# A change to a kernel

A Trainium2 kernel in Tile. Each change is traced through the code before it is run; then its result is given, and at the end why.

## The inputs

From the reference program:

~~~python
D_MODEL = 2048
BATCH = 1
SEQ = 1024
DEPTH = 1
D_MIX = D_MODEL
POOL_WIDTH = D_MIX // 2
N_POOL_GROUPS = 4
POOL_GROUP_WIDTH = POOL_WIDTH // N_POOL_GROUPS
POOL_WINDOWS = (2, 4, 8, 16)
ATTN_WIDTH = D_MIX - POOL_WIDTH
HEAD_DIM = 128
N_HEADS = ATTN_WIDTH // HEAD_DIM
N_KV_HEADS = 2
HEAD_GROUP = N_HEADS // N_KV_HEADS
IDX_HEADS = 16
IDX_DIM = 64
TOPK_MAX = 256
ATTN_BLOCK = 128
N_BUCKETS = 32
MAX_DISTANCE = 128
N_GROUPS = 4
EXPERTS_PER_GROUP = 8
N_EXPERTS = N_GROUPS * EXPERTS_PER_GROUP
TOPK_EXPERTS = 2
D_EXPERT = D_MODEL // 4
MOE_BLOCK = 128
EPS = 1e-6
NEG_INF = -1e30
P_IN = (POOL_WIDTH + N_HEADS * HEAD_DIM + 2 * N_KV_HEADS * HEAD_DIM
        + IDX_HEADS * IDX_DIM + IDX_DIM + IDX_HEADS)
kernel_name = "hybrid_pool_dsa_hmoe_block"
_drawn_inputs = setup_inputs
def setup_inputs(seed: int = 0) -> dict:
    key = jax.random.key(seed)
    ks = jax.random.split(key, 20)
    f32 = jnp.float32
    nrm = lambda k, shape, sc: jax.random.normal(k, shape, f32) * sc
    return {
        "x": nrm(ks[0], (BATCH, SEQ, D_MODEL), 1.0),
        "c": nrm(ks[1], (BATCH, D_MODEL), 1.0),
        "w_ada": nrm(ks[2], (DEPTH, D_MODEL, 6 * D_MODEL), 0.5 * D_MODEL ** -0.5),
        "b_ada": nrm(ks[3], (DEPTH, 6 * D_MODEL), 0.02),
        "g_mix": 1.0 + nrm(ks[4], (DEPTH, D_MODEL), 0.05),
        "w_in": nrm(ks[5], (DEPTH, D_MODEL, P_IN), D_MODEL ** -0.5),
        "w_pool": nrm(ks[6], (DEPTH, N_POOL_GROUPS, POOL_GROUP_WIDTH, POOL_GROUP_WIDTH), POOL_GROUP_WIDTH ** -0.5),
        "pool_scale": 1.0 + nrm(ks[7], (DEPTH, POOL_WIDTH), 0.1),
        "rel_bias": nrm(ks[8], (N_BUCKETS, N_HEADS), 0.5),
        "w_out": nrm(ks[9], (DEPTH, D_MIX, D_MODEL), D_MIX ** -0.5),
        "g_ffn": 1.0 + nrm(ks[10], (DEPTH, D_MODEL), 0.05),
        "w_group": nrm(ks[11], (DEPTH, D_MODEL, N_GROUPS), D_MODEL ** -0.5),
        "b_group": nrm(ks[12], (DEPTH, N_GROUPS), 0.01),
        "w_router": nrm(ks[13], (DEPTH, D_MODEL, N_EXPERTS), D_MODEL ** -0.5),
        "b_router": nrm(ks[14], (DEPTH, N_EXPERTS), 0.01),
        "w_gate": nrm(ks[15], (DEPTH, N_EXPERTS, D_MODEL, D_EXPERT), D_MODEL ** -0.5),
        "w_up": nrm(ks[16], (DEPTH, N_EXPERTS, D_MODEL, D_EXPERT), D_MODEL ** -0.5),
        "w_down": nrm(ks[17], (DEPTH, N_EXPERTS, D_EXPERT, D_MODEL), D_EXPERT ** -0.5),
        "g_final": 1.0 + nrm(ks[18], (D_MODEL,), 0.05),
    }
def setup_inputs(seed=0):
    import zlib
    import numpy as np
    out = dict(_drawn_inputs(seed))
    spreads = {}
    factors = {'g_mix': 3.957, 'rel_bias': 4.409, 'g_ffn': 3.101, 'b_group': 8.0, 'b_router': 8.0}
    for name, (base, spread) in spreads.items():
        noise = np.random.default_rng([zlib.crc32(name.encode()), seed]).standard_normal(out[name].shape)
        drawn = base * np.exp(spread * noise) if base else spread * noise
        out[name] = __import__('jax').numpy.asarray(drawn.astype(out[name].dtype))
    for name, factor in factors.items():
        out[name] = (out[name] * factor).astype(out[name].dtype)
    return out
~~~

## The kernel

This version passes the check below. Parts that the changes do not touch are left out, as marked.

~~~python
import math
from collections import deque
from contextlib import ExitStack
import concourse.bass as bass
import concourse.tile as tile
from concourse import mybir
from concourse._compat import with_exitstack
F32 = mybir.dt.float32
F32R = mybir.dt.float32r
BF16 = mybir.dt.bfloat16
I32 = mybir.dt.int32
AF = mybir.ActivationFunctionType
OP = mybir.AluOpType
AX = mybir.AxisListType
PSUM = bass.MemoryType.PSUM
DRAM = bass.MemoryType.DRAM
P = 128
D = 2048
KT = D // P
S = 1024
HT = 512
NB = S // P
# ... lines 23 to 28 left out
NE = 32
# ... lines 30 to 34 left out
C_U, C_Q, C_K, C_V, C_QI, C_KI = 0, 1024, 2048, 2304, 2560, 3584
# ... lines 36 to 62 left out
def hybrid_block(ctx, tc, x, c, w_ada, b_ada, g_mix, w_in, w_pool, pool_scale, rel_bias, w_out,
# ... lines 64 to 67 left out
    w_ada, b_ada, g_mix, w_in = w_ada[0], b_ada[0], g_mix[0], w_in[0]
    w_pool, pool_scale, w_out, g_ffn = w_pool[0], pool_scale[0], w_out[0], g_ffn[0]
# ... lines 70 to 85 left out
    cst = ctx.enter_context(tc.tile_pool(name="cst", bufs=1))
    psum = ctx.enter_context(tc.tile_pool(name="psum", bufs=1, space=PSUM))
    last = tc.keep_in_program_order
    def mm_ps():
        return psum.tile([P, 512], F32, name="mm", bufs=4)
    def tr_ps():
        return psum.tile([P, 512], F32, name="tr", bufs=4)
    def split(hi, lo, src, pin=None):
        for i in (nc.scalar.copy(hi, src), nc.vector.tensor_sub(lo, src, hi.bitcast(F32))):
            if pin:
                pin(i)
# ... lines 97 to 102 left out
    ident = cst.tile([P, P], F32, name="ident")
    before = cst.tile([P, P], BF16, name="before")
    onesb = cst.tile([P, P], BF16, name="onesb")
# ... lines 106 to 111 left out
    def rstd(r, ss):
        n = r.shape[-1]
        nc.vector.tensor_scalar(r, ss, 1.0 / D, EPS, op0=OP.mult, op1=OP.add)
        y, z = [cst.tile([P, 4], F32, name=f"rs{i}", bufs=4)[:, :n] for i in range(2)]
        nc.scalar.sqrt(y, r)
        nc.vector.reciprocal(y, y)
        nc.vector.tensor_mul(z, y, y)
        nc.vector.tensor_mul(z, z, r)
        nc.vector.tensor_scalar(z, z, -0.5, 1.5, op0=OP.mult, op1=OP.add)
        nc.vector.tensor_mul(r, y, z)
# ... lines 122 to 127 left out
    a1 = cst.tile([P, KT], F32, name="a1")
    s1 = cst.tile([P, KT], F32, name="s1")
    psc = cst.tile([P, 8], F32, name="psc")
# ... lines 131 to 133 left out
    with ExitStack() as es:
        hp = {hf: es.enter_context(tc.tile_pool(name=f"hp{hf}", bufs=1)) for hf in (1, 0)}
        hTh, xnT = [[None, None] for _ in range(KT // 4)], [[None, None] for _ in range(KT // 2)]
        hTl = [[None, None] for _ in range(KT // 2)]
        for hf in (1, 0):
            for k in range(KT // 2):
                xnT[k][hf] = hp[hf].tile([P, 2, HT], F32, name="xnT", tag=f"ring{hf}", bufs=KT // 2)
        def hh(k, hf):
            return hTh[k // 4][hf][:, k % 4, :]
        def hl(k, hf):
            return hTl[k // 2][hf][:, k % 2, :]
        wst = es.enter_context(tc.tile_pool(name="wst", bufs=2))
        ev = es.enter_context(tc.tile_pool(name="ev", bufs=4))
        sm = es.enter_context(tc.tile_pool(name="sm", bufs=3))
        jp = wst.tile([P, P], I32, name="jp", tag="wraw")
        nc.gpsimd.iota(jp, pattern=[[1, P]], base=0, channel_multiplier=-1)
        nc.vector.tensor_scalar(ident, jp, 0.0, None, op0=OP.is_equal)
        nc.vector.tensor_scalar(before, jp, 0.0, None, op0=OP.is_gt)
        def evt():
            return ev.tile([P, 528], F32, name="ev")
        def load_w(col0, k0, nk, w):
            wt = max(w, P)
            raw = wst.tile([P, nk, wt], F32, name="wraw")
# ... lines 157 to 159 left out
            hi = wst.tile([P, nk, wt], F32R, name="whi")
# ... lines 161 to 177 left out
        def tick(rate, at, of, fill, cols=1):
# ... lines 179 to 182 left out
        def col(col0, rate, fill=(), bank=mm_ps, by_half=False, ps=None, width=P, pin=None):
# ... lines 184 to 186 left out
            for i in range(4):
# ... lines 188 to 190 left out
                hi, lo = w[c]
# ... lines 192 to 198 left out
        def key(g, fill=()):
            ps = col(C_K + g * P, RATE if fill else RATE2, fill, pin=last if fill else None)
            for hf in range(2):
                hi, lo = evt()[:, :HT].bitcast(F32R), evt()[:, :HT].bitcast(F32R)
                split(hi, lo, ps[hf])
                for i, t in enumerate((hi, lo)):
                    nc.sync.dma_start(kT_d[i][g * P:(g + 1) * P, hf * HT:(hf + 1) * HT], t.bitcast(F32))
        def pool_weights(pl, g):
            wp = evt()[:, :512].rearrange("p (k n) -> p k n", k=2)
# ... lines 208 to 210 left out
            split(wph, wpl, wp)
            return wph, wpl
        def pool_mix(pl, g, wp, ps, bank):
# ... lines 214 to 216 left out
            def parts(hf):
                us[hf] = []
                for i in range(2):
                    uh = pl.tile([P, HT], F32R, name=f"uh{i}")
                    ul = pl.tile([P, HT], F32R, name=f"ul{i}")
                    split(uh, ul, ps[i][hf])
                    us[hf].append((uh, ul))
            def mix(hf, i):
# ... lines 225 to 229 left out
                z = pl.tile([P, 16 + HT], F32, name=f"z{i}")
# ... lines 231 to 234 left out
                nc.scalar.mul(z[:, 16:], py, psc[:, m:m + 1])
                if hf == 0:
                    zs[i] = pl.tile([P, 16], F32, name=f"zh{i}")
                    nc.gpsimd.tensor_copy(zs[i], z[:, HT:])
                s0, d = z, 1
                while d < w:
                    sn = evt()
                    l0 = 16 - w + 2 * d
                    (nc.vector if g == 2 else nc.gpsimd).tensor_add(sn[:, l0:], s0[:, l0:], s0[:, l0 - d:16 + HT - d])
                    s0 = sn
                    d *= 2
                e = evt()[:, :HT]
                nc.vector.scalar_tensor_tensor(e, s0[:, 16:], 1.0 / w, z[:, 16:], op0=OP.mult, op1=OP.subtract)
                if hf == 0:
                    cn = sm.tile([P, 16], F32, name="cn")
# ... lines 250 to 255 left out
                nc.sync.dma_start(yT_d[m * P:(m + 1) * P, hf * HT:(hf + 1) * HT], e)
            return parts, mix
        def pair(g, bank, rate=0, fill=(), before=None):
# ... lines 259 to 263 left out
            for k in range(KT):
                if before:
                    before(k)
                if k % 4 == 0:
                    hi, lo = weights(C_U + g * 256, k, 4, 256)
                tick(rate, k, 16, fill, 2)
                for i in range(2):
                    ii = slice(i * P, (i + 1) * P)
                    for hf in range(2):
                        mm3(ps[i][hf], (hi[:, k % 4, ii], lo[:, k % 4, ii]), (hh(k, hf), hl(k, hf)),
                            k == 0, k == KT - 1, last if before else None)
# ... lines 275 to 277 left out
        def pool_fill(g, wp, ps, pl, bank, at=(1, 8, 11, 14, 22, 26)):
# ... lines 279 to 281 left out
        e0 = es.enter_context(ExitStack())
        st0 = e0.enter_context(tc.tile_pool(name="st0", bufs=1))
        ple = e0.enter_context(tc.tile_pool(name="ple", bufs=1, side="right", reuse_waits="tile"))
        bsc = st0.tile([P, KT], F32, name="bsc")
        bsh = st0.tile([P, KT], F32, name="bsh")
        gmx = st0.tile([P, KT], F32, name="gmx")
        unit = st0.tile([P, 32], F32, name="unit")
        nc.gpsimd.memset(unit, 0.0)
        nc.gpsimd.memset(unit[:, 0:1], 1.0)
# ... lines 291 to 341 stand in the diff
            nk, kc = cw // P, 1024 // cw
            pa = tr_ps()
            pre = 8 if k_ else 0
            n, n_mm = 0, KT - pre * 3 // 4
            for k0 in range(0, KT, 4):
                wts = []
                for k in range(k0, k0 + 4, kc):
                    wts.append(st0.tile([P, kc, cw], F32, name="wt", tag="wa", bufs=6))
                    nc.sync.dma_start(wts[-1], w_ada_v[:, k:k + kc, c0:c0 + cw])
                terms = [(cs[:, k0 + k:k0 + k + 1], wts[k // kc][:, k % kc, :]) for k in range(4)]
                if k0 < pre:
                    s0 = wts[0][:, 0, :]
                    nc.vector.tensor_scalar_mul(s0, s0, terms[0][0])
                    for c_, w_ in terms[1:]:
                        nc.vector.scalar_tensor_tensor(s0, w_, c_, s0, op0=OP.mult, op1=OP.add)
                    lhs = [(unit, s0)]
                else:
                    lhs = [(csz[:, k0 + k, :], t[1]) for k, t in enumerate(terms)]
                for l_, r_ in lhs:
                    q = n % 4
                    last(nc.tensor.matmul(pa[32 * q:32 * q + 32, :cw], l_, r_, start=(n < 4), stop=(n >= n_mm - 4)))
# ... lines 363 to 365 left out
            e = evt()
            nc.scalar.copy(e[:, :cw], pa[:, :cw])
            pc = tr_ps()
            for i in range(nk):
                nc.tensor.matmul(pc[:, i:i + 1], e[:, i * P:(i + 1) * P], ones[:, 0:1], start=True, stop=True)
            ks = slice(k_, k_ + nk)
            t1 = sm.tile([P, 4], F32, name="t1")
            nc.vector.tensor_add(t1[:, :nk], pc[:, :nk], bsc[:, ks])
            nc.vector.scalar_tensor_tensor(a1[:, ks], t1[:, :nk], 1.0, gmx[:, ks], op0=OP.add, op1=OP.mult)
            for k2 in range(k_ // 2, (k_ + nk) // 2):
                for hf in range(2):
                    xs = xnT[k2][hf]
# ... lines 378 to 388 stand in the diff
            for k0 in range(0, KT, 4):
                wt = []
                for i in range(0, 4, 2):
                    wt.append(st0.tile([P, 2, 512], F32, name="wt", tag="wa", bufs=6))
                    nc.sync.dma_start(wt[-1], w_ada_v[:, k0 + i:k0 + i + 2, c0:c0 + 512])
                for k in range(2):
                    nc.scalar.mul(wt[1][:, k, :], wt[1][:, k, :], cs[:, k0 + k + 2:k0 + k + 3])
                nc.gpsimd.tensor_add(wt[1][:, 0, :], wt[1][:, 0, :], wt[1][:, 1, :])
                for k in range(2):
                    if k0 + k == 0:
                        nc.vector.tensor_scalar_mul(sacc, wt[0][:, 0, :], cs[:, 0:1])
                    else:
                        nc.vector.scalar_tensor_tensor(sacc, wt[0][:, k, :], cs[:, k0 + k:k0 + k + 1], sacc,
                                                       op0=OP.mult, op1=OP.add)
                nc.vector.tensor_add(sacc, sacc, wt[1][:, 0, :])
            pc = bank()
            for i in range(4):
                nc.tensor.matmul(pc[:, i:i + 1], sacc[:, i * P:(i + 1) * P], ones[:, 0:1], start=True, stop=True)
            ks = slice(k4 * 4, k4 * 4 + 4)
            nc.vector.tensor_add(s1[:, ks], pc[:, :4], bsh[:, ks])
        def shifted(k):
            for hf in range(2):
                h = evt()[:, :HT]
                hi, lo, s_ = hh(k, hf), hl(k, hf), s1[:, k:k + 1]
                if hf or k % 3 == 2:
                    nc.gpsimd.tensor_add(h, hi.bitcast(F32), lo.bitcast(F32))
                    nc.scalar.activation(hi, h, AF.Identity, bias=s_)
                    nc.vector.scalar_tensor_tensor(lo, h, s_, hi.bitcast(F32), op0=OP.add, op1=OP.subtract)
                else:
                    nc.vector.scalar_tensor_tensor(h, hi.bitcast(F32), s_, lo.bitcast(F32), op0=OP.add, op1=OP.add)
                    split(hi, lo, h)
# ... lines 420 to 424 left out
        ps = pair(3, mm_ps, before=ahead)
        f = pool_fill(3, pool_weights(ple, 3), ps, ple, mm_ps, (0, 4, 6, 8, 12, 14))
        f = f[:4] + [(8 + i, lambda i=i: shift(i, mm_ps)) for i in range(2)] + f[4:]
        f += [(16 + i, lambda i=i: shift(i, mm_ps)) for i in range(2, 4)]
        ps = pair(2, tr_ps, fill=f)
        for k in range(KT):
            shifted(k)
        f = pool_fill(2, pool_weights(ple, 2), ps, ple, tr_ps)
        ps = col(C_KI, RATE, f, width=80)
        e0.close()
        p2 = keep.enter_context(tc.tile_pool(name="p2", bufs=1, side="right", reuse_waits="tile"))
        sc = [p2.tile([P, (b + 1) * P], F32, name=f"sc{b}") for b in range(NB)]
        ad = es.enter_context(tc.tile_pool(name="ad", bufs=1, reuse_waits="tile"))
        W = 256
        steps = [(r, n, k) for r in range(4) for n in range(D // W) for k in range(KT)]
        adw, adp, acc = {}, {}, {}
        def ada_load(i):
            r, n, k = steps[i]
            adw[i] = ad.tile([P, W], F32, name="adw", bufs=4)
            last(
                nc.sync.dma_start(adw[i], w_ada_v[:, k, (r + 2) * D + n * W:(r + 2) * D + (n + 1) * W]))
        def ada_mul(i):
            r, n, k = steps[i]
            if k == 0:
                acc[r, n] = ad.tile([P, W], F32, name="adacc", bufs=2)
                dst = acc[r, n]
            else:
                dst = adp[i] = ad.tile([P, W], F32, name="adp", bufs=2)
            last(nc.scalar.mul(dst, adw.pop(i), cs[:, k:k + 1]))
# ... lines 454 to 468 left out
        def topk(blocks, act):
# ... lines 470 to 478 left out
            def count(op=OP.is_ge, exact=False, src=None):
                for j, b in enumerate(blocks):
                    jk = (junk[0] if b in act and not exact else junk[1])[:, :n_[j]]
# ... lines 482 to 524 left out
            def mark(j, b):
                t, left = th.bitcast(F32)[:, j:j + 1], cn[:, j:j + 1]
                prev = 0.0
                for c0 in range(0, n_[j], 512):
# ... lines 529 to 533 left out
                    pv = p2.tile([P, 1], F32, name="tk_pv", bufs=2)
# ... lines 535 to 619 left out
        with ExitStack() as e1:
            pl = e1.enter_context(tc.tile_pool(name="pl", bufs=1, reuse_waits="tile"))
            def query(h, fill=()):
                ps = col(C_Q + h * P, RATE2, fill, tr_ps)
                for hf in range(2):
                    hi, lo = evt()[:, :HT].bitcast(F32R), evt()[:, :HT].bitcast(F32R)
# ... lines 626 to 633 left out
            def bucket():
                bk, rl = [pl.tile([P, 16 + HT], F32, name=n, tag=f"z{i}")[:32, :384] for i, n in enumerate(("bk", "rl"))]
# ... lines 636 to 647 left out
            def bias(h):
                pb = tr_ps()
                nc.tensor.matmul(pb[:, :384], rb[:, h:h + 1].to_broadcast([32, P]), t5[0], start=True, stop=True)
                e = evt()
                nc.scalar.copy(e[:, :384], pb[:, :384])
                nc.sync.dma_start(tb_d[h].rearrange("(q j) -> q j", j=384), e[:, :384])
            def value(hf):
                ps = [mm_ps() for _ in range(4)]
                for k0 in range(0, KT, 4):
                    hi, lo = weights(C_V, k0, 4, 256)
                    for t in range(4):
                        tick(RATE2, 0, 16, [])
                        for k in range(4):
                            mm3(ps[t][:, :256], (hh(k0 + k, hf)[:, t * P:(t + 1) * P], hl(k0 + k, hf)[:, t * P:(t + 1) * P]),
                                (hi[:, k, :], lo[:, k, :]), k0 + k == 0, k0 + k == KT - 1)
                for t in range(0, 4, 2):
                    hi, lo = evt()[:, :HT].bitcast(F32R), evt()[:, :HT].bitcast(F32R)
                    for i in range(2):
                        ii = slice(i * 256, (i + 1) * 256)
                        split(hi[:, ii], lo[:, ii], ps[t + i][:, :256])
                    r0 = hf * HT + t * P
                    for i, t_ in enumerate((hi, lo)):
# ... lines 670 to 675 left out
            for h in range(NH):
# ... lines 677 to 680 left out
                if h == 4:
                    wp = pool_weights(pl, 1)
                    f = pool_fill(1, wp, pair(1, mm_ps, RATE2), pl, tr_ps)
# ... lines 684 to 687 left out
            ps = [col(C_U, RATE2), [mm_ps(), mm_ps()]]
            parts, mix = pool_mix(pl, 0, wp, ps, tr_ps)
# ... lines 690 to 694 left out
    if dbg.get("stop") == "ip":
        later.drain()
        for b in range(NB):
# ... lines 698 to 701 left out
    def pool_of(es, name):
        return es.enter_context(tc.tile_pool(name=name, bufs=1, reuse_waits="tile"))
    wp0 = [pool_of(wo1, f"wo0_{i}") for i in range(4)]
    wp1 = wo1.enter_context(tc.tile_pool(name="wo1", bufs=1, reuse_waits="tile"))
    def out_chunk(k0, n4, pool):
        raw = wp1.tile([P, 2, 512], F32, name="oraw", bufs=2)
        nc.sync.dma_start(raw, w_out[k0 * P:(k0 + 2) * P, n4 * 512:(n4 + 1) * 512].rearrange("(k p) n -> p k n", p=P))
        hi = pool.tile([P, 2, 512], F32R, name="ohi", bufs=2)
        lo = pool.tile([P, 2, 512], F32R, name="olo", bufs=2)
        split(hi, lo, raw)
        return hi, lo
    def load_mix(hf, k, pool):
        src = yT_d if k < 8 else oT_d
        mf = wp1.tile([P, HT], F32, name="mf", bufs=2)
        nc.sync.dma_start(mf, src[(k % 8) * P:(k % 8 + 1) * P, hf * HT:(hf + 1) * HT])
        h = pool.tile([P, HT], F32R, name=f"mh{k}")
# ... lines 718 to 724 stand in the diff
        at = es.enter_context(tc.tile_pool(name="at", bufs=1, reuse_waits="tile"))
        kT = [[kv.tile([P, 2, HT], F32R, name=f"kT{hf}_{i}") for i in range(2)] for hf in range(2)]
        vv = [[(at if hf else kv).tile([P, 4, 256], F32R, name=f"vv{hf}_{i}") for i in range(2)] for hf in range(2)]
        qs = {}
        def load_kv(hf):
            cs_ = slice(hf * HT, (hf + 1) * HT)
            for i in range(2):
                nc.sync.dma_start(kT[hf][i].bitcast(F32), kT_d[i][:, cs_].rearrange("(g p) t -> p g t", p=P))
# ... lines 733 to 743 left out
        def probs(b, g):
# ... lines 745 to 748 left out
            for hh in range(4):
                h = g * 4 + hh
# ... lines 751 to 756 left out
                for c0 in range(0, n, 512):
                    w = min(512, n - c0)
                    ps = mm_ps()
# ... lines 760 to 767 left out
                nc.vector.tensor_reduce(st[:, 0:1], mx[:, :np_], axis=AX.X, op=OP.max, negate=True)
                nc.scalar.activation(L[:, :n], L[:, :n], AF.Exp, bias=st[:, 0:1], scale=1.0,
                                     accum_out=st[:, 1:2])
                nc.vector.reciprocal(st[:, 2:3], st[:, 1:2])
                if hh % 2:
                    nc.scalar.mul(L[:, :n], L[:, :n], st[:, 2:3])
# ... lines 774 to 777 left out
        def weigh(b, g, pr):
            po = tr_ps()
            for s_ in range(b + 1):
                pt = tr_ps()
                for hh in range(4):
                    nc.tensor.transpose(pt[:, hh * P:(hh + 1) * P], pr[hh][:, s_ * P:(s_ + 1) * P], ident)
                ph = lg.tile([P, 512], F32R, name="pTh", bufs=2)
                pl_ = lg.tile([P, 512], F32R, name="pTl", bufs=2)
                split(ph, pl_, pt)
# ... lines 787 to 789 left out
            nc.scalar.copy(oe, po)
# ... lines 791 to 798 left out
        def row_sum(i):
            r, n0 = i // 4, i % 4 * 512
            ro = at.tile([P, 512], F32, name="ro")
            nc.sync.dma_start(ro[0:1, :], b_ada[(r + 2) * D + n0:(r + 2) * D + n0 + 512].rearrange("(o n) -> o n", o=1))
            pa = tr_ps()
            last(nc.tensor.matmul(pa[:32, :], ones, accs.pop(i), start=True, stop=True))
# ... lines 805 to 809 left out
        for i, (b, g) in enumerate(order):
# ... lines 811 to 833 left out
        last(nc.sync.dma_start(t, bass.AP(tensor=src.tensor, offset=src.offset, ap=[[0, P], [1, src.shape[-1]]])))
# ... lines 835 to 842 left out
    with ExitStack() as es:
        wp2 = pool_of(es, "wo2")
        wp3 = [pool_of(es, f"wo3_{i}") for i in range(4)]
        wo = es.enter_context(tc.tile_pool(name="wo", bufs=1, reuse_waits="tile"))
# ... lines 847 to 852 left out
        slot = wo.tile([P, P], F32, name="slot")
        tokn = wo.tile([P, NB], F32, name="tokn")
        nc.gpsimd.iota(slot, pattern=[[1, P]], base=0, channel_multiplier=0, allow_small_or_imprecise_dtypes=True)
# ... lines 856 to 877 left out
        def columns(src):
            pt = tr_ps()
            for j in range(4):
                nc.tensor.transpose(pt[:, j * P:(j + 1) * P], src[:, j * P:(j + 1) * P], ident)
            hT = wo.tile([P, 4, P], F32, name="h2T", bufs=2)
            nc.scalar.copy(hT, pt.rearrange("p (a b) -> p a b", b=P))
            return hT
        def logits(po, hT, n4):
            for j in range(4):
                nc.tensor.matmul(po, hT[:, j, :], wr[:, n4 * 4 + j, :], start=(j == 0), stop=(j == 3))
        def rows_of(t, src):
            last(nc.sync.dma_start(t, src.rearrange("(k p) -> k p", p=P)))
        def const_logits():
            po = tr_ps()
# ... lines 892 to 895 left out
        def first_max(dst, val, n):
            m, tmp, m2 = small("m", 4), small(f"tmp{n}", 4, n), small("m2", 4)
            nc.vector.tensor_reduce(m, val, axis=AX.X, op=OP.max)
            nc.vector.tensor_tensor(tmp, val, bc(m[:, :, None], 4, n), op=OP.is_equal)
            nc.vector.tensor_tensor(tmp, tmp, bc(nm[:, None, NE - n:], 4, n), op=OP.mult)
            nc.vector.tensor_reduce(m2, tmp, axis=AX.X, op=OP.max)
            nc.vector.tensor_tensor(dst, tmp, bc(m2[:, :, None], 4, n), op=OP.is_equal)
            return m
        tb0 = wo.tile([P, 96], F32, name="tb0")
        abs_ = [wo.tile([P, 4, NE], BF16, name=f"ab{hf}") for hf in range(2)]
        def router(hf, st):
            ht = slice(hf * 4, hf * 4 + 4)
            ss, r = small("ss", 4), small("r", 4)
            nc.vector.tensor_reduce(ss, st["ssq"], axis=AX.X, op=OP.add)
            rstd(r, ss)
            st["r"] = r
            lg = st["lg"]
            nc.vector.tensor_tensor(lg, lg, bc(r[:, :, None], 4, 36), op=OP.mult)
# ... lines 914 to 920 left out
            nc.vector.tensor_tensor(ex, g4, bc(mg[:, :, None], 4, 4), op=OP.subtract)
            nc.scalar.activation(ex, ex, AF.Exp)
            nc.vector.tensor_scalar(o4, o4, 1.0, -NEG, op0=OP.subtract, op1=OP.mult)
# ... lines 924 to 928 left out
            nc.vector.tensor_reduce(sx, ex, axis=AX.X, op=OP.add)
            nc.vector.scalar_tensor_tensor(em, oh[:, 0, ht, :], GONE, em, op0=OP.mult, op1=OP.add)
# ... lines 931 to 934 left out
            nc.vector.scalar_tensor_tensor(g0, d2, 1.0, sx, op0=OP.add, op1=OP.mult)
            nc.vector.reciprocal(gt[:, 0, ht], g0)
            nc.vector.tensor_mul(gt[:, 1, ht], gt[:, 0, ht], d2)
        def tables(hf):
            ht = slice(hf * 4, hf * 4 + 4)
            ab = abs_[hf]
            nc.vector.tensor_add(ab, oh[:, 0, ht, :], oh[:, 1, ht, :])
            pp = tr_ps()
            for t in range(4):
                seen = [abs_[i // 4][:, i % 4, :] for i in range(hf * 4 + t)]
                for i, v in enumerate(seen):
                    nc.tensor.matmul(pp[:, t * NE:(t + 1) * NE], onesb, v, start=(i == 0), stop=False)
# ... lines 947 to 950 left out
            for j in range(2):
                scr = small("scr", 4, NE)
                nc.vector.tensor_tensor(scr, pp[:, :P].rearrange("p (t e) -> p t e", e=NE), oh[:, j, ht, :], op=OP.mult)
                nc.vector.tensor_reduce(rk[:, j, ht], scr, axis=AX.X, op=OP.add)
                nc.vector.tensor_tensor(sel[:, j], bc(slot[:, None, :], 4, P), bc(rk[:, j, ht, None], 4, P),
                                        op=OP.is_equal)
                nc.vector.tensor_tensor(rv[j][:, :, 0, :], oh[:, j, ht, :], bc(tokn[:, ht, None], 4, NE), op=OP.mult)
                nc.vector.tensor_tensor(rv[j][:, :, 1, :], oh[:, j, ht, :], bc(gt[:, j, ht, None], 4, NE), op=OP.mult)
                nc.scalar.copy(rv[j][:, :, 2, :], oh[:, j, ht, :])
            pa = tr_ps()
# ... lines 961 to 964 left out
            if hf == 0:
                nc.vector.tensor_copy(tb0, pa[:, :96])
                return
            dmp = small("dmp", NE)
            nc.vector.tensor_add(tb0, tb0, pa[:, :96])
            nc.vector.tensor_scalar(dmp, tb0[:, 64:], -1.0, 1.0, op0=OP.mult, op1=OP.add)
            nc.vector.tensor_scalar(dmp, dmp, pid, float(S), op0=OP.mult, op1=OP.add)
            nc.vector.tensor_add(sidx, dmp, tb0[:, :32])
            nc.vector.tensor_copy(sgat, tb0[:, 32:64])
            pc = tr_ps()
            for i in range(NB):
                nc.tensor.matmul(pc[:, :NE], onesb, abs_[i // 4][:, i % 4, :], start=(i == 0), stop=(i == NB - 1))
            nc.vector.tensor_copy(cnt, pc[:, :NE])
        def accum(mix, ps, n4, k_from, k_to, mid=None):
            late = 4 if k_to == KT else 0
            for k0 in range(k_from, k_to - late, 2):
                if k0 == 8 and mid:
                    mid()
                hi, lo = out_chunk(k0, n4, wp1 if k0 % 4 or k_to == 8 else wp2)
                for t in range(4):
                    tt = slice(t * P, (t + 1) * P)
                    for k in (k0, k0 + 1):
                        mm3(ps[t], (mix[k][0][:, tt], mix[k][1][:, tt]), (hi[:, k - k0, :], lo[:, k - k0, :]),
                            k == 0, k == KT - 1)
            if late:
                cks = [out_chunk(KT - 4, n4, wp2), out_chunk(KT - 2, n4, wp1)]
                for t in range(4):
                    tt = slice(t * P, (t + 1) * P)
                    for k in range(KT - 4, KT):
                        hi, lo = cks[(k - KT + 4) // 2]
                        mm3(ps[t], (mix[k][0][:, tt], mix[k][1][:, tt]), (hi[:, k % 2, :], lo[:, k % 2, :]),
                            False, k == KT - 1)
        def load_x(hf, st, n4):
            ns = slice(n4 * 512, (n4 + 1) * 512)
            for t in range(4):
                xc = st["x"][n4, t] = wo.tile([P, 512], F32, name="xc", bufs=8)
                r0 = (hf * 4 + t) * P
                last(nc.sync.dma_start(xc, x[r0:r0 + P, ns]))
        def residual(hf, st, ps, n4):
            ns = slice(n4 * 512, (n4 + 1) * 512)
            for t in range(4):
# ... lines 1006 to 1012 left out
                nc.scalar.activation(e2_, x1, AF.Square, accum_out=st["ssq"][:, t, n4:n4 + 1])
                if n4 == 0:
                    st["g"][t] = wo.tile([P, D], F32, name="g", bufs=4)
                fast.tensor_mul(tiled(st["g"][t][:, ns]), mixed(x1), tiled(a2[:, ns]))
                nc.sync.dma_start(ya_d[r0:r0 + P, ns], x1)
        def score(st, n4):
            po = tr_ps()
            for t in range(4):
                logits(po[:, t * 36:(t + 1) * 36], columns(st["g"][t][:, n4 * 512:(n4 + 1) * 512]), n4)
            pv = po[:, :144].rearrange("p (t n) -> p t n", n=36)
            if n4 == 0:
                nc.vector.tensor_copy(st["lg"], pv)
            else:
                nc.vector.tensor_add(st["lg"], st["lg"], pv)
        def finish(hf, st):
            router(hf, st)
            for t in range(4):
                g = st["g"][t]
                nc.scalar.mul(g, g, st["r"][:, t:t + 1])
                for ns, eng in ((slice(0, 512), nc.vector), (slice(512, D), nc.gpsimd)):
# ... lines 1033 to 1037 left out
        for hf in range(2):
            mix = [load_mix(hf, k, (wp0 + wp3)[k // 2]) for k in range(KT)]
            st = {"x": {}, "g": [None] * 4, "ssq": small("ssq", 4, 4), "lg": small("lg", 4, 36)}
            banks = [[(tr_ps if n4 % 2 else mm_ps)() for _ in range(4)] for n4 in range(2 if hf == 0 else 0)]
            for n4 in range(len(banks)):
                accum(mix, banks[n4], n4, 0, 8)
            for n4 in range(4):
# ... lines 1045 to 1047 left out
                else:
                    ps = [mm_ps() for _ in range(4)]
                    accum(mix, ps, n4, 0, KT, (lambda: score(st, n4 - 1)) if hf and n4 else None)
                load_x(hf, st, n4)
                if hf == 0 and n4 == 0:
                    row_bc(gt1, row_d[0])
                    mod_rows()
                    for c4 in range(4):
                        for w, cs_ in ((w_group, slice(0, 4)), (w_router, slice(4, 36))):
                            last(nc.sync.dma_start(wr[:, c4 * 4:c4 * 4 + 4, cs_], w[c4 * 512:(c4 + 1) * 512, :]
# ... lines 1058 to 1075 left out
                    finish(0, st)
            else:
                score(st, 3)
                finish(1, st)
    wo1.close()
    if dbg.get("stop") == "wo":
        nc.sync.dma_start(dbg["sgat"], sgat)
        nc.sync.dma_start(dbg["sidx"], sidx)
        return
    def gather(A, idx, fill=False):
        xg = A.xg()
        if fill:
            nc.vector.memset(xg, 0.0)
        nc.gpsimd.indirect_dma_start(out=xg[:CAP], out_offset=None, in_=h2_d,
                                     in_offset=bass.IndirectOffsetOnAxis(ap=idx[:CAP], axis=0),
                                     bounds_check=S - 1, oob_is_err=False)
        return xg
    def columns_of(A, xg):
        xh, xl = A.xh(), A.xl()
        for k4 in range(4):
            pt = tr_ps()
            for j in range(4):
                k = k4 * 4 + j
                nc.tensor.transpose(pt[:, j * P:(j + 1) * P], xg[:, k * P:(k + 1) * P], ident)
            ks = slice(k4 * 4, k4 * 4 + 4)
            split(xh[:, ks, :], xl[:, ks, :], pt.rearrange("p (a b) -> p a b", b=P))
# ... lines 1102 to 1108 left out
    def load(A, src):
        raw = A.raw()
        nc.sync.dma_start(raw, src)
        return raw
    def halves(A, raw, pin=None):
        out = []
        for i in (0, 2):
            hi, lo = A.hilo()
            split(hi, lo, raw[:, i:i + 2, :], pin)
            out += [(hi[:, j, :], lo[:, j, :]) for j in range(2)]
            pin = None
        return out
    def hidden(A, chunks, xh, xl, nxt=None):
        pgu = []
        for _ in range(2):
            ps, k = mm_ps(), 0
# ... lines 1125 to 1135 left out
        pt = tr_ps()
        for k in range(4):
            nc.tensor.transpose(pt[:, k * P:(k + 1) * P], sg[:, k * P:(k + 1) * P], ident)
        ah, al = A.ah(), A.al()
        split(ah, al, pt.rearrange("p (a b) -> p a b", b=P))
        return ah, al, wd0, res
    def gated(y, py, gate, gt2, n4):
        ns = slice(n4 * 512, (n4 + 1) * 512)
        nc.vector.scalar_tensor_tensor(y[:, ns], py, gate, gt2[:, ns], op0=OP.mult, op1=OP.mult)
    def expert(A, chunks, gt2, xh, xl, gate, nxt=None):
        ah, al, w, res = hidden(A, chunks, xh, xl, nxt)
        py = [mm_ps() for _ in range(4)]
        for k in range(4):
            if k:
                w = halves(A, chunks(), last if k == 1 else None)
# ... lines 1151 to 1153 left out
        for n4 in range(4):
            ns = slice(n4 * 512, (n4 + 1) * 512)
            nc.scalar.mul(y[:, ns], py[n4], gate)
            nc.gpsimd.tensor_mul(y[:, ns], y[:, ns], gt2[:, ns])
        return y, res
    def scatter(y, idx):
        nc.gpsimd.indirect_dma_start(out=ya_d, out_offset=bass.IndirectOffsetOnAxis(ap=idx[:CAP], axis=0),
                                     in_=y[:CAP], in_offset=None, compute_op=OP.add,
                                     bounds_check=S - 1, oob_is_err=False)
    class Tiles:
# ... lines 1164 to 1166 left out
        def xg(self):
            return self.x.tile([P, D], F32, name="xg", bufs=self.bufs)
# ... lines 1169 to 1178 left out
        def y(self):
            return self.m.tile([P, D], F32, name="y", bufs=self.bufs)
        def raw(self):
            self.n += 1
            pool, bufs = self.raws[(self.n - 1) % len(self.raws)]
            return pool.tile([P, 4, 512], F32, name="raw", bufs=bufs)
        def hilo(self):
            self.h += 1
            pool, bufs = self.halves[(self.h - 1) % len(self.halves)]
            return [pool.tile([P, 2, 512], F32R, name=n, bufs=bufs) for n in ("hi", "lo")]
    def spread(dst, row):
        for c4 in range(4):
            ps = tr_ps()
            for j in range(4):
                nc.tensor.matmul(ps[:, j * P:(j + 1) * P], ident[:KT, c4 * 4 + j:c4 * 4 + j + 1].to_broadcast([KT, P]),
                                 row, start=True, stop=True)
            nc.scalar.copy(dst[:, c4 * 512:(c4 + 1) * 512], ps)
    mo_ = ctx.enter_context(ExitStack())
    r03 = [pool_of(mo_, f"raw{i}") for i in range(4)]
    mx = pool_of(mo_, "mx")
    mh = pool_of(mo_, "mh")
    r47 = [pool_of(mo_, f"raw{i}") for i in range(4, 8)]
    mg = pool_of(mo_, "mg")
    A = Tiles(mx, [(p_, 1) for p_ in r03 + r47 + [mx]], 2)
    gt2 = mg.tile([P, D], F32, name="gt2")
    spread(gt2, gt2r)
    srcs = [c_ for e in range(NE) for c_ in weight_chunks(w_gate[e], w_up[e], w_down[e])]
    early = deque(load(A, srcs.pop(0)) for _ in range(9))
    xgs = deque(gather(A, sidx[:, e:e + 1], True) for e in range(2))
    NOV = 20
    with ExitStack() as es:
        ov = pool_of(es, "ov")
        slot = ov.tile([P, P], F32, name="slot")
        nc.gpsimd.iota(slot, pattern=[[1, P]], base=0, channel_multiplier=0, allow_small_or_imprecise_dtypes=True)
# ... lines 1213 to 1218 left out
        while d < NE:
# ... lines 1220 to 1235 left out
        with tc.For_i(0, nov, 1) as it:
            with ExitStack() as e2:
# ... lines 1238 to 1240 left out
                nc.vector.tensor_tensor(le, ce[:, None, :].to_broadcast([P, NOV, NE]),
                                        od[:, :, None].to_broadcast([P, NOV, NE]), op=OP.is_le)
                nc.vector.tensor_reduce(oe_, le, axis=AX.X, op=OP.add)
                nc.vector.tensor_tensor(le, le, nb[:, None, :].to_broadcast([P, NOV, NE]), op=OP.mult)
                nc.vector.tensor_reduce(oj, le, axis=AX.X, op=OP.add)
                nc.vector.tensor_sub(oj, od, oj)
                nc.vector.tensor_scalar(oj, oj, 1.0, float(CAP), op0=OP.add, op1=OP.mult)
# ... lines 1248 to 1255 left out
                pt_ = tr_ps()
                for t in range(NB):
                    for j in range(2):
                        scr = lp.tile([P, NE], F32, name="oscr")
                        mm_ = lp.tile([P, 2], F32, name="omm")
                        nc.vector.scalar_tensor_tensor(scr, oh1, 1.0, oh[:, j, t, :], op0=OP.mult, op1=OP.mult,
                                                       accum_out=mm_[:, 0:1])
                        nc.vector.tensor_sub(mm_[:, 1:2], rk[:, j, t:t + 1], ej[:, 1:2])
                        sel = lp.tile([P, P], F32, name="osel")
                        nc.vector.tensor_scalar(sel, slot, mm_[:, 1:2], mm_[:, 0:1], op0=OP.is_equal, op1=OP.mult)
# ... lines 1266 to 1269 left out
                        nc.tensor.matmul(pt_[:, :4], sel, rv, start=(t == 0 and j == 0),
                                         stop=(t == NB - 1 and j == 1))
# ... lines 1272 to 1274 left out
                nc.vector.tensor_scalar(od_[:, 2:3], pt_[:, 2:3], -1.0, 1.0, op0=OP.mult, op1=OP.add)
                nc.vector.tensor_scalar(od_[:, 3:4], od_[:, 2:3], pid, float(S), op0=OP.mult, op1=OP.add)
                nc.vector.tensor_add(ix, od_[:, 3:4], pt_[:, 0:1])
                g2_ = lp.tile([P, D], F32, name="og2")
# ... lines 1279 to 1310 left out
    ss = m.tile([P, NB, 4], F32, name="ss")
    rr = m.tile([P, NB, 4], F32, name="rr")
    ys = []
    py = [mm_ps() for _ in range(4)]
# ... lines 1315 to 1317 left out
        for n4 in range(4):
# ... lines 1319 to 1322 left out
    for n4 in range(4):
# ... lines 1324 to 1335 left out
    def norm_steps(t):
        xt, r, v, y_, z = xts[t], *(rr[:, t, i:i + 1] for i in range(4))
# ... lines 1338 to 1349 left out
        last(nc.vector.scalar_tensor_tensor(z, y_, y_, v, op0=OP.mult, op1=OP.mult))
# ... lines 1351 to 1364 left out
        for n4 in range(4):
# ... lines 1366 to 1392 left out
~~~

## The check

Each version is built for the chip and then run in the instruction-level simulator with its race detector on. The run must end, and the outputs must be finite and agree with the reference within bounds. A version can fail by a data race, a semaphore race, a deadlock, NaN or inf, wrong values, a read of memory that it has not written, or a refusal by the build. The simulator fills memory that was never written with NaN and refuses most reads of bytes that still belong to an earlier tile. Tile gives a tile its slot at its first write; tiles of one tag take their slots in the order in which the code first writes them, while other ready work may be reordered; a deadlock over slots is found when the kernel is built.

## Change 1, to the kernel above

~~~diff
--- before.py
+++ after.py
@@ -291,51 +291,17 @@
         csz = st0.tile([P, KT, 32], F32, name="csz", tag="acc", bufs=2)
         nc.gpsimd.memset(csz, 0.0)
         nc.vector.tensor_copy(csz[:, :, 0], cs)
-        for t in range(NB):
-            hf, tc_ = t // 4, t % 4
-            xt = hp[hf].tile([P, D], F32, name="xt", tag=f"hT{hf}", bufs=4)
-            nc.sync.dma_start(xt, x[t * P:(t + 1) * P, :])
-            r = sm.tile([P, 2], F32, name="r")
-            ss = sm.tile([P, 4], F32, name="ss")
-            for n4 in range(4):
-                jk = mm_ps()
-                nc.scalar.activation(jk, xt[:, n4 * 512:(n4 + 1) * 512], AF.Square, accum_out=ss[:, n4:n4 + 1])
-            nc.vector.tensor_reduce(r[:, 0:1], ss, axis=AX.X, op=OP.add)
-            rstd(r[:, 1:2], r[:, 0:1])
-            nc.vector.tensor_scalar_mul(xt[:, :1536], xt[:, :1536], r[:, 1:2])
-            nc.gpsimd.tensor_scalar_mul(xt[:, 1536:], xt[:, 1536:], r[:, 1:2])
-            for k2 in range(KT // 2):
-                pt = tr_ps()
-                for j in range(2):
-                    k = k2 * 2 + j
-                    nc.tensor.transpose(pt[:, j * P:(j + 1) * P], xt[:, k * P:(k + 1) * P], ident)
-                dst = xnT[k2][hf][:, :, tc_ * P:(tc_ + 1) * P]
-                src = pt[:, :2 * P].rearrange("p (a b) -> p a b", b=P)
-                if k2 % 2 == 0:
-                    nc.scalar.copy(dst, src)
-                else:
-                    nc.vector.tensor_copy(dst, src)
-        vec = evt()[:16, :512].rearrange("k (a p) -> k a p", p=P)
-        nc.sync.dma_start(vec[:, 0, :], b_ada[2048:4096].rearrange("(k p) -> k p", p=P))
-        nc.sync.dma_start(vec[:, 1, :], b_ada[0:2048].rearrange("(k p) -> k p", p=P))
-        nc.sync.dma_start(vec[:, 2, :], g_mix.rearrange("(k p) -> k p", p=P))
-        nc.sync.dma_start(vec[:8, 3, :], pool_scale.rearrange("(k p) -> k p", p=P))
-        pv = tr_ps()
-        for i, (dst, n) in enumerate(((bsc, 16), (bsh, 16), (gmx, 16), (psc, 8))):
-            nc.tensor.transpose(pv[:, i * 16:i * 16 + n], vec[:n, i, :], ident[:n, :n])
-            nc.vector.tensor_copy(dst, pv[:, i * 16:i * 16 + n])
-        for hf in range(2):
-            for k4 in range(KT // 4):
-                hTh[k4][hf] = hp[hf].tile([P, 4, HT], F32R, name="hTh", tag=f"hT{hf}", bufs=4)
         starts, k_done = {}, 0
         for cw in (512, 512, 512, 256, 256):
             starts[k_done] = cw
             k_done += cw // P
         steps_done = [0]
         def ahead(k):
-            while steps_done[0] < min(20, k + 7 + 2 * max(0, k - 9)):
+            while steps_done[0] < (steps_done[0] + 1 if k is None else min(20, k + 7 + 2 * max(0, k - 9))):
                 next(steps)
                 steps_done[0] += 1
+                if k is None:
+                    return
         def scaled(k_):
             cw = starts[k_]
             c0 = 2048 + k_ * P
@@ -378,11 +344,50 @@
                     hTl[k2][hf] = hp[hf].tile([P, 2, HT], F32R, name="hTl", tag=f"ring{hf}", bufs=KT // 2)
                     for j in range(2):
                         k = k2 * 2 + j
-                        h = evt()[:, :HT]
-                        nc.scalar.mul(h, xs[:, j, :], a1[:, k:k + 1])
-                        split(hh(k, hf), hl(k, hf), h)
+                        hi, a_ = hh(k, hf), a1[:, k:k + 1]
+                        nc.scalar.mul(hi, xs[:, j, :], a_)
+                        nc.vector.scalar_tensor_tensor(hl(k, hf), xs[:, j, :], a_, hi.bitcast(F32), op0=OP.mult,
+                                                       op1=OP.subtract)
             yield
         steps = (None for k_ in starts for _ in scaled(k_))
+        for t in range(NB):
+            hf, tc_ = t // 4, t % 4
+            xt = hp[hf].tile([P, D], F32, name="xt", tag=f"hT{hf}", bufs=4)
+            nc.sync.dma_start(xt, x[t * P:(t + 1) * P, :])
+            r = sm.tile([P, 2], F32, name="r")
+            ss = sm.tile([P, 4], F32, name="ss")
+            for n4 in range(4):
+                jk = mm_ps()
+                nc.scalar.activation(jk, xt[:, n4 * 512:(n4 + 1) * 512], AF.Square, accum_out=ss[:, n4:n4 + 1])
+            nc.vector.tensor_reduce(r[:, 0:1], ss, axis=AX.X, op=OP.add)
+            rstd(r[:, 1:2], r[:, 0:1])
+            nc.vector.tensor_scalar_mul(xt[:, :1536], xt[:, :1536], r[:, 1:2])
+            nc.gpsimd.tensor_scalar_mul(xt[:, 1536:], xt[:, 1536:], r[:, 1:2])
+            for k2 in range(KT // 2):
+                pt = tr_ps()
+                for j in range(2):
+                    k = k2 * 2 + j
+                    nc.tensor.transpose(pt[:, j * P:(j + 1) * P], xt[:, k * P:(k + 1) * P], ident)
+                dst = xnT[k2][hf][:, :, tc_ * P:(tc_ + 1) * P]
+                src = pt[:, :2 * P].rearrange("p (a b) -> p a b", b=P)
+                if k2 % 2 == 0:
+                    nc.scalar.copy(dst, src)
+                else:
+                    nc.vector.tensor_copy(dst, src)
+            if t in (4,5,6):
+                ahead(None)
+        vec = evt()[:16, :512].rearrange("k (a p) -> k a p", p=P)
+        nc.sync.dma_start(vec[:, 0, :], b_ada[2048:4096].rearrange("(k p) -> k p", p=P))
+        nc.sync.dma_start(vec[:, 1, :], b_ada[0:2048].rearrange("(k p) -> k p", p=P))
+        nc.sync.dma_start(vec[:, 2, :], g_mix.rearrange("(k p) -> k p", p=P))
+        nc.sync.dma_start(vec[:8, 3, :], pool_scale.rearrange("(k p) -> k p", p=P))
+        pv = tr_ps()
+        for i, (dst, n) in enumerate(((bsc, 16), (bsh, 16), (gmx, 16), (psc, 8))):
+            nc.tensor.transpose(pv[:, i * 16:i * 16 + n], vec[:n, i, :], ident[:n, :n])
+            nc.vector.tensor_copy(dst, pv[:, i * 16:i * 16 + n])
+        for hf in range(2):
+            for k4 in range(KT // 4):
+                hTh[k4][hf] = hp[hf].tile([P, 4, HT], F32R, name="hTh", tag=f"hT{hf}", bufs=4)
         def shift(k4, bank):
             c0 = k4 * 512
             sacc = st0.tile([P, 512], F32, name="sacc", tag="acc", bufs=2)
@@ -718,7 +723,6 @@
         l = pool.tile([P, HT], F32R, name=f"ml{k}")
         split(h, l, mf)
         return h, l
-    mix0 = {}
     with ExitStack() as es:
         kv = es.enter_context(tc.tile_pool(name="kv", bufs=1, reuse_waits="tile"))
         lg = es.enter_context(tc.tile_pool(name="lg", bufs=1, reuse_waits="tile"))
~~~

### Trace

1. Hunks in diff order.
 - Hunk 1 removes the x loop, the `vec`/`pv` block and the `hTh` allocation from before `scaled`. It touches, among others, tags `hT{hf}`, `mm`, `tr`, `ring{hf}` and `ev`. `ahead` gains a `None` mode that takes one step.
 - Hunk 2, inside `scaled`: the `h = evt()` temporary and its `split` go. `nc.scalar.mul` now writes `hi` directly, and a `scalar_tensor_tensor` writes `hl(k, hf)` from `xs`. Tags: `hT{hf}`, `ring{hf}`.
 - Hunk 2, after `steps`: the removed blocks return unchanged, plus `if t in (4,5,6): ahead(None)`. Tags `wa`, `tr`.
 - Hunk 3 drops `mix0 = {}`.

2. `ahead(None)`: the condition is `steps_done[0] < steps_done[0] + 1`, so one `next(steps)` runs, the count rises by one and the call returns. After t=4,5,6 the count is 3. The numeric branch is not evaluated for `None`. At `pair(3, ..., before=ahead)`, k=0 gives min(20, 7) = 7, so four more steps run. At k=15 the target is 20, as before. The count closes.

3. Can one of the three early steps reach `hh(k, hf)` while `hTh[k4][hf]` is still `None`? Lines 363 to 365 are left out. The passing code takes 20 `next` calls over five `scaled` bodies, so at least 20 yields exist. Each body has its final `yield` plus at most one per `k0` trip if the unseen lines hold a single yield. An average of four per body needs three or more inside the loop. With that layout the first three steps cover k0 = 0, 4, 8 of chunk 0, and `e = evt()`, `bsc`, `gmx`, `hh` belong to the fourth, taken in `pair` after the `vec` block and the `hTh` loop. The exact lines are unseen, but the count agrees with this reading.

4. Are the inputs of the early steps written? `unit`, `csz` and its copy from `cs` stand above the loop. Chunk 0 has `pre = 8 if k_ else 0` = 0, so its terms use `csz[:, k0 + k, :]`, and n_mm = 16. Each `k0` loads two `wt` tiles `[P, 2, 512]`; three steps load six, and `wa` has bufs=6, each released by its matmuls. No hold-up.

5. `pa = tr_ps()` is now held from t=4 to the fourth step while t=5,6,7 ask for 24 more `tr` tiles and `pv`. Does a held bank block a tag with bufs=4? In the passing `weigh`, `po = tr_ps()` lives across up to eight `pt = tr_ps()` until `nc.scalar.copy(oe, po)`. A strict ring would need the slot of `po` back on the way, so slots must come from whatever is free. Three banks remain for the transposes, each emptied by its `scalar.copy` or `tensor_copy`. This closes.

6. Does the interleaving disturb accumulation in `pa`? The Trainium skill's PSUM page says a `first_mm` clears bits only in its own 2 KiB bank and the quadrants written. `pa` holds a bank alone, each quadrant 32*q starts once with `start=(n < 4)`, and the x transposes go to other banks. Closed.

7. Operand legality of the new pair. `nc.scalar.mul(hi, xs[:, j, :], a_)` has an SBUF source, a `[P, 1]` scale and an F32R output, as `scalar.copy(hi, ...)` had. The `scalar_tensor_tensor` has two SBUF tensors and a `[P, 1]` scalar, all from partition 0, with the shape `[P, 512]`. `shifted` uses the same form with an F32R output. Arithmetic: hi is rounded x·a, lo = x·a − hi. The values are right.

8. Where does `hl(k, hf)` live? `xnT[k][hf]` is `hp[hf].tile([P, 2, HT], ..., tag=f"ring{hf}", bufs=KT // 2)` for k in 0..7, which is eight tiles in eight slots. `hTl[k2][hf]` uses the same tag and the same bufs=8. So for one half all eight slots hold `xnT[0..7]` once the x loop has written them, and each `hTl` must take the slot of an `xnT` tile that has been released. A release depends on all accessors of the tile.

9. The old code, first trip, k_=0, k2=0, hf=0. j=0: `mul(h, xs[:, 0, :])`, then `split(hh, hl, h)`, whose subtraction first writes `hTl[0][0]`. j=1: `mul(h, xs[:, 1, :])`. The readers of `xnT[0][0]` were only the two `scalar.mul`, writing `ev` tiles. Both could be scheduled before the first subtraction, since `ev` has four slots and other ready work may move. Then `xnT[0][0]` is released, its slot goes to `hTl[0][0]`, and the subtraction reads `h`, not `xs`. No cycle.

10. The new code, same trip. The first write of `hTl[0][0]` is
 `scalar_tensor_tensor(hl(0, 0), xs[:, 0, :], a_, hi.bitcast(F32), ...)`.
 It reads `xs = xnT[0][0]`, so `xnT[0][0]` cannot be released before this instruction. Can another slot serve? `xnT[1][0]` has as readers two `scalar.mul` and two `scalar_tensor_tensor`, and those two write `hTl[1][0]`, which is first written after `hTl[0][0]` within the tag. The same holds for `xnT[2..7][0]`: each last reader writes `hTl[m][0]` with m above 0. So all eight slots wait for an instruction that itself waits for one of them.

11. Can `hTl[0][0]` be first written before `xnT[7][0]` takes the eighth slot? Tiles of one tag are first written in code order, and the copies into `xnT[0..7][0]` at t=0 come earlier in the code than step four. Half 0 is even filled before any `ahead(None)`. For hf=1 the eight are filled at t=4. No ninth slot appears on the printed lines, and no reordering helps, because the instruction holds its own input: the read and the slot request are in one instruction.

12. Remaining places. `hi` goes to `hTh`, tag `hT{hf}`, bufs=4: its slots come from the `xt` tiles, whose last readers are the transposes, with no tie to `hTh`. Fine. `mix0` is not used on any printed line, and the diff shows no other use.

13. Weighing: the early steps, the held bank and the arithmetic hold up. The first write of `hTl[0][0]` needs a slot of `ring0` while reading a tile that fills one of its eight slots, and every other slot is bound behind it. This is certain on every schedule and is met when slots are assigned, before any run. The forecast is a slot deadlock found at the build.

Verdict before the run: it deadlocks (chance of passing: 4 in 100).

### Result

The version deadlocked.

~~~text
DeadlockException: Deadlock detected!
Tile cn_1883 (needed by I-1884, InstIota from kernel.py::250) is waiting for a slot of tag 'cn' (without tag= or offset=, a tile's tag is its name) of pool 'sm' (bufs=3); all of that tag's slots are held by cn_1191, cn_1232, cn_1847.
Tile wraw_1067 (needed by I-1068, InstDMACopy from kernel.py::159) is waiting for a slot of tag 'wraw' (without tag= or offset=, a tile's tag is its name) of pool 'wst' (bufs=2); all of that tag's slots are held by wraw_831, wraw_944.
Tile whi_833 (needed by I-835, InstTensorCopy from kernel.py::94) is waiting for a slot of tag 'whi' (without tag= or offset=, a tile's tag is its name) of pool 'wst' (bufs=2); all of that tag's slots are held by whi_708, whi_714.
Tile hTl_659 (needed by I-661, InstTensorScalarPtr from kernel.py::349) is waiting for a slot of tag 'ring0' of pool 'hp0' (bufs=8); all of that tag's slots are held by xnT_106, xnT_107, xnT_108, xnT_109, xnT_110, xnT_111, xnT_112, xnT_113.
Tile hTl_664 (needed by I-666, InstTensorScalarPtr from kernel.py::349) is waiting for a slot of tag 'ring1' of pool 'hp1' (bufs=8); all of that tag's slots are held by xnT_100, xnT_101, xnT_102, xnT_103, xnT_104, xnT_105, xnT_98, xnT_99.
Tile wt_849 (needed by I-850, InstDMACopy from kernel.py::316) is waiting for a slot of tag 'wa' of pool 'st0' (bufs=6); all of that tag's slots are held by wt_730, wt_732, wt_781, wt_802, wt_823, wt_825.
If the tiles on a line above must be live at the same time, raise bufs= for their tag or give some of them another tag.
  line 1393, in kernel: with _tile.TileContext(nc, schedule_with_timeline_sim=True) as tc:
~~~

## Trying a fix

Step 10 found it: hTl_659, needed by I-661 at line 349, wants a ring0 slot while xnT_106 to xnT_113 hold all eight; hTl_664 repeats it on ring1. The repair tried here lets both readers of each xnT tile finish before its hTl is first written.

~~~diff
--- before.py
+++ after.py
@@ -343,10 +343,13 @@
                     xs = xnT[k2][hf]
                     hTl[k2][hf] = hp[hf].tile([P, 2, HT], F32R, name="hTl", tag=f"ring{hf}", bufs=KT // 2)
+                    ds = [evt()[:, :HT] for _ in range(2)]
                     for j in range(2):
                         k = k2 * 2 + j
                         hi, a_ = hh(k, hf), a1[:, k:k + 1]
                         nc.scalar.mul(hi, xs[:, j, :], a_)
-                        nc.vector.scalar_tensor_tensor(hl(k, hf), xs[:, j, :], a_, hi.bitcast(F32), op0=OP.mult,
+                        nc.vector.scalar_tensor_tensor(ds[j], xs[:, j, :], a_, hi.bitcast(F32), op0=OP.mult,
                                                        op1=OP.subtract)
+                    for j in range(2):
+                        nc.scalar.copy(hl(k2 * 2 + j, hf), ds[j])
             yield
         steps = (None for k_ in starts for _ in scaled(k_))
~~~

Both products are now read from xs into hi and an ev tile before the first copy asks for the ring slot, and the copy reads only ev, so the cycle is gone. Two of the four ev slots are held per xnT tile, as the passing code also needed, and no space is added. The early steps and the bank that pa holds, which never reached a run, could still hide a second fault; that weighs moderately. Chance of passing: 85 in 100.

The patched version passed the check.

The run confirms that the slot cycle is gone and that the early steps, the direct write of `hi` and the held `pa` bank pass together; it was not on a chip. The patch cures the fault. It gives up the direct write of `hl(k, hf)`: the two `ev` tiles per `xnT` tile return, and two `nc.scalar.copy` into `hl` stand where the old `split` had two into `hi`. Each `xnT` tile has four readers there, two `nc.scalar.mul` and two `scalar_tensor_tensor`, not the two that the text before the patch names; all four can finish before the first copy. The patch changes nothing on the tags `cn`, `wraw`, `whi` and `wa`, so the waits that the message lists there were no faults of their own. No printed line shows another place to mend. No hunk was tested alone.

## Why change 1 failed

A tile takes its slot at its first write, in code order within a tag, and a release waits for every accessor. An instruction can therefore not read the tile whose slot its own output needs. Before the change, `h = evt()[:, :HT]` kept that read apart from the first write into `ring{hf}`.

On a chip. The build stops while the instructions are being ordered, so no program exists and nothing reaches a chip.

The trace in hindsight. The forecast was right. Step 10 decided it, prepared by the slot count in step 8 and contrasted with the old order in step 9; step 11 closed the reordering escape.

Step 3 rested on left-out lines: the place of the inner yields is not printed. The patched version keeps all three early steps and passed, which bears out that they do not reach `hTh` too soon, and agrees with steps 5 and 6 on the held `pa` bank. Of step 7, the direct write of `hi` and the product minus `hi` were run with right values. The lo part goes through an `ev` tile there, so its direct write as F32R was not run.

To carry over. When a temporary between an input tile and an output tile is removed and both share one tag whose slots are all full, check whether the output's first write now reads the very tile whose slot it needs, or whether some read of that tile must wait for that write.
